# A change to a kernel

A Trainium2 kernel in raw Bass. Each change is traced through the code before it is run; then its result is given, and at the end why.

## The inputs

From the reference program:

~~~python
D_MODEL = 1024
BATCH = 1
SEQ = 512
DEPTH = 1
CHUNK = 64
CONV_CH = 512
CONV_WIDTH = 31
N_HEADS = 8
HEAD_DIM = 64
N_KV = 2
ATTN_W = N_HEADS * HEAD_DIM
IDX_HEADS = 8
IDX_DIM = 32
TOPK_MAX = 256
Q_BLOCK = 128
REL_BUCKETS = 32
REL_MAX_DIST = 128
N_GROUPS = 4
EXPERTS_PER_GROUP = 8
N_EXPERTS = N_GROUPS * EXPERTS_PER_GROUP
EXPERT_FF = 256
TOP_IN_GROUP = 2
EPS = 1e-6
SPLITS = (2 * CONV_CH, ATTN_W, N_KV * HEAD_DIM, N_KV * HEAD_DIM,
          IDX_HEADS * IDX_DIM, IDX_DIM, IDX_HEADS, D_MODEL, D_MODEL)
IN_COLS = 2 * CONV_CH + ATTN_W + 2 * N_KV * HEAD_DIM + IDX_HEADS * IDX_DIM + IDX_DIM + IDX_HEADS + 2 * D_MODEL
kernel_name = "hybrid_conv_dsa_hmoe_block"
_drawn_inputs = setup_inputs
def setup_inputs(seed: int = 0) -> dict:
    key = jax.random.key(seed)
    ks = jax.random.split(key, 24)
    nrm = lambda k, shape, scale: jax.random.normal(k, shape, jnp.float32) * scale
    D = D_MODEL
    return {
        "x": nrm(ks[0], (BATCH, SEQ, D), 1.0),
        "g_mix": 1.0 + nrm(ks[1], (DEPTH, D), 0.01),
        "w_in": nrm(ks[2], (DEPTH, D, IN_COLS), D ** -0.5),
        "conv_w": nrm(ks[3], (DEPTH, CONV_WIDTH, CONV_CH), CONV_WIDTH ** -0.5),
        "conv_b": nrm(ks[4], (DEPTH, CONV_CH), 0.01),
        "conv_ln_g": 1.0 + nrm(ks[5], (DEPTH, CONV_CH), 0.01),
        "conv_ln_b": nrm(ks[6], (DEPTH, CONV_CH), 0.01),
        "w_conv_out": nrm(ks[7], (DEPTH, CONV_CH, D), CONV_CH ** -0.5),
        "w_attn_out": nrm(ks[8], (DEPTH, ATTN_W, D), ATTN_W ** -0.5),
        "w_out": nrm(ks[9], (DEPTH, D, D), D ** -0.5),
        "rel_bias": nrm(ks[10], (REL_BUCKETS, N_HEADS), 0.5),
        "g_ffn": 1.0 + nrm(ks[11], (DEPTH, D), 0.01),
        "w_group_router": nrm(ks[12], (DEPTH, D, N_GROUPS), D ** -0.5),
        "b_group_router": nrm(ks[13], (DEPTH, N_GROUPS), 0.01),
        "w_expert_router": nrm(ks[14], (DEPTH, N_GROUPS, D, EXPERTS_PER_GROUP), D ** -0.5),
        "b_expert_router": nrm(ks[15], (DEPTH, N_GROUPS, EXPERTS_PER_GROUP), 0.01),
        "w_e_gate": nrm(ks[16], (DEPTH, N_EXPERTS, D, EXPERT_FF), D ** -0.5),
        "w_e_up": nrm(ks[17], (DEPTH, N_EXPERTS, D, EXPERT_FF), D ** -0.5),
        "w_e_down": nrm(ks[18], (DEPTH, N_EXPERTS, EXPERT_FF, D), EXPERT_FF ** -0.5),
        "g_final": 1.0 + nrm(ks[19], (D,), 0.01),
    }
def setup_inputs(seed=0):
    import zlib
    import numpy as np
    out = dict(_drawn_inputs(seed))
    spreads = {}
    factors = {'conv_ln_g': 16.42,
     'conv_ln_b': 15.753,
     'b_group_router': 23.119,
     'b_expert_router': 15.564,
     'g_final': 32.144,
     'g_mix': 3.13,
     'conv_b': 2.685,
     'g_ffn': 5.189}
    for name, (base, spread) in spreads.items():
        noise = np.random.default_rng([zlib.crc32(name.encode()), seed]).standard_normal(out[name].shape)
        drawn = base * np.exp(spread * noise) if base else spread * noise
        out[name] = __import__('jax').numpy.asarray(drawn.astype(out[name].dtype))
    for name, factor in factors.items():
        out[name] = (out[name] * factor).astype(out[name].dtype)
    return out
~~~

## The kernel

This version passes the check below. Parts that the changes do not touch are left out, as marked.

~~~python
from contextlib import ExitStack
import numpy as np
import concourse.bass as bass
from concourse import mybir
F32 = mybir.dt.float32
BF16 = mybir.dt.bfloat16
I32 = mybir.dt.int32
U32 = mybir.dt.uint32
ALU = mybir.AluOpType
ACT = mybir.ActivationFunctionType
AX = mybir.AxisListType.X
P = 128
BANK = 512
NEG = -3.0e38
MASKED = -1.0e30
EPS = 1e-6
CHUNK = 64
HEAD_DIM = 64
TOPK = 128
BIG_ROW = 4096
BUCKET_STARTS = [0, 1, 2, 3, 4, 5, 6, 7, 8, 12, 16, 23, 32, 46, 64, 91]
def bucket_runs(lowest, highest):
    ends = [s - 1 for s in BUCKET_STARTS[1:]] + [1 << 20]
    runs = []
    for k in range(15, -1, -1):
        runs.append((-ends[k], -max(BUCKET_STARTS[k], 1), 16 + k))
    for k in range(16):
        runs.append((BUCKET_STARTS[k], ends[k], k))
    clipped = [(max(a, lowest), min(b, highest), k) for a, b, k in runs]
    return [(a, b, k) for a, b, k in clipped if a <= b]
def spread(ap, axis, n):
    shape = list(ap.shape)
    shape.insert(axis, n)
    return ap.unsqueeze(axis).to_broadcast(shape)
def build(nc, x, g_mix, w_in, conv_w, conv_b, conv_ln_g, conv_ln_b, w_conv_out, w_attn_out, w_out,
          rel_bias, g_ffn, w_gr, b_gr, w_er, b_er, w_e_gate, w_e_up, w_e_down, g_final, out):
    _, T, D = x.shape
    TB = T // P
    KD = D // P
    C = conv_w.shape[2]
    CC = C // P
    TAPS = conv_w.shape[1]
    PAD = TAPS - 1
    H = rel_bias.shape[1]
    NG, EG = w_er.shape[1], w_er.shape[3]
    NE = NG * EG
    FF = w_e_gate.shape[3]
    SLOTS = 64
    PAIRS = NE // 2
    MAXT = 32
    assert PAIRS + (2 * T - PAIRS) // SLOTS < MAXT
    IH, ID = 8, 32
    LW = NG + NE
    GROUP = 4
    QI0 = 2 * C + H * HEAD_DIM + 2 * P
    KI0 = QI0 + IH * ID
    GATE0 = KI0 + ID + IH
    NSMALL = ID + IH
    h2_dram = nc.dram_tensor("h2_rows", (T, D), F32).ap()
    y_dram = nc.dram_tensor("expert_rows", (2 * T, D), F32).ap()
    bias_dram = nc.dram_tensor("bias_by_distance", (H, P, 640), F32).ap()
    with ExitStack() as ctx:
        def sb(name, shape, dt=F32):
            return ctx.enter_context(nc.sbuf_tensor(name, shape, dt))
        def sem(name):
            return ctx.enter_context(nc.semaphore(name))
        bank = [ctx.enter_context(nc.psum_tensor(f"bank{i}", [P, BANK], F32)) for i in range(8)]
        REG = 2 * 3 * 2048
# ... lines 69 to 89 left out
        gates = sb("gates", [P, 2 * KD, T])
        gA, gB = gates[:, 0:KD, :], gates[:, KD:2 * KD, :]
        h2row = gates[:, KD:2 * KD, :].rearrange("p k n -> p (k n)").rearrange("p (b n) -> p b n", b=TB)
        gflat = gates[:, :, :].rearrange("p k n -> p (k n)")
        xg = gflat[:, 0:1024]
        xTs = gflat[:, 1024:2048].rearrange("p (k n) -> p k n", k=KD)
        hid = gflat[:, 2048:2304]
        sil = gflat[:, 2304:2560]
        hidT = gflat[:, 2560:2816].rearrange("p (j n) -> p j n", j=2)
        ys = gflat[:, 2816:3840]
        yrow = gflat[:, 4096:8192].rearrange("p (u n) -> p u n", u=4)
        conv_buf = sb("conv_buf", [P, 2 * CC, T])
        yv, sT = conv_buf[:, 0:CC, :], conv_buf[:, CC:2 * CC, :]
        h2T = conv_buf
        qT = sb("qT", [P, CC, T])
        g_bc = qT[:, :, :].rearrange("p k n -> p (k n)").rearrange("p (u n) -> p u n", u=2)
        qiT = sb("qiT", [P, 2, T])
        kiT = sb("kiT", [P, T])
        vrow = sb("v_rows", [P, TB, P])
        glu = sb("glu", [P, CC, PAD + T])
        oT = glu[:, :, 0:T]
        sig = sb("sig", [P, 2, T])
        score = sb("score", [P, T])
        work = sb("work", [P, T])
        vT, wiT = work, score[0:IH, :]
        mask = sb("mask", [P, 1280])
        MOFF = [0, 128, 384, 768]
# ... lines 117 to 119 left out
        before = sb("before", [P, P], BF16)
# ... lines 121 to 125 left out
        mhalf = sb("mhalf", [P, 1])
# ... lines 127 to 146 left out
        def piece(words):
            cut[0] += words
            return gluf[:, cut[0] - words:cut[0]]
# ... lines 150 to 174 left out
        ohv = mask[:, 256:768].bitcast(BF16).rearrange("p (c u n) -> p c u n", c=2 * TB, u=2)
        inv = sb("inv", [P, MAXT])
        dst = sb("dst", [P, MAXT])
        dsti = sb("dsti", [P, MAXT], I32)
        toki = sb("toki", [P, MAXT], I32)
        sidx = sb("sidx", [P, MAXT], U32)
        gidx = sb("gidx", [P, MAXT], U32)
        carrier = sb("carrier", [P, 3])
        gi1 = sb("gi1", [P, 1], U32)
        si1 = sb("si1", [P, 1], U32)
        wts = sb("wts", [P, 2, TB])
        ld_x = [sem(f"ld_x{b}") for b in range(TB)]
        ld_rows = sem("ld_rows")
        ld_gmix = sem("ld_gmix")
        ld_relb = sem("ld_relb")
        ld_win = [sem("ld_win0"), sem("ld_win1")]
# ... lines 191 to 195 left out
        ld_gbc = sem("ld_gbc")
        st_bias = sem("st_bias")
        ld_bias = sem("ld_bias")
        st_h2 = sem("st_h2")
        ld_gu = [sem("ld_gu0"), sem("ld_gu1")]
        ld_dn = [sem("ld_dn0"), sem("ld_dn1")]
        gather_done = sem("gather_done")
        scatter_done = sem("scatter_done")
        ld_y = [sem("ld_y0"), sem("ld_y1")]
        st_out = sem("st_out")
        names = """consts_ready ss_done var_ready rstd_ready h_ready cv_mm xt_mm xt_ev g_ready proj_mm proj_ev
            glu_done conv_step vt_mm vt_ev ix_mm ix_relu ix_acc mask_ready conv_ready ln_mm yc_ready sq_ready
            lnvar_ready lnrstd_ready z_ready silu_ready co_mm co_ev bm_ready qk_mm lg_done nm_ready ex_done
            p_ready pt_mm pt_ev pv_mm ot_ev ao_mm ao_ev merged wo_mm wo_ev h2_ready x2_mm x2_ev wr_ready
            rt_mm rt_ev exp_in exp_out m_ready rank_mm oh_ready tab_mm tab_ready gu_mm silu_g hid_ready
            hidT_mm hidT_ev y_mm yev_a yev_v xg_mm xtev_a xtev_v idx_copy y_add o_ready dve_chain pool_chain
            init_mem ys_free""".split()
        S = {n: sem(n) for n in names}
        block = ctx.enter_context(nc.Block())
        group_col = [g * GROUP * P for g in range(4)] + [GATE0 + g * GROUP * P for g in range(4)]
        attn = [(b, g) for b in range(TB) for g in range(2)]
        tiles_before = [sum(b2 + 1 for b2, _ in attn[:i]) for i in range(len(attn) + 1)]
        w_in2 = w_in[0].rearrange("(p k) n -> p k n", k=KD)
        @block.sync
        def _(sp):
            for b in range(TB):
                sp.dma_start(xr[:, b, :], x[0, b * P:(b + 1) * P, :]).then_inc(ld_x[b], 16)
            for g in range(8):
                if g >= 2:
                    sp.wait_ge(S["proj_mm"], GROUP * (g - 1) + (1 if g - 2 > 3 else 0))
                sp.dma_start(win[g % 2], w_in2[:, :, group_col[g]:group_col[g] + GROUP * P])\
                    .then_inc(ld_win[g % 2], 16)
# ... lines 228 to 234 left out
            sp.wait_ge(S["mask_ready"], TB - 1)
            sp.dma_start(bias, bass.AP(bias_dram.tensor, P - 1, [[640 - 1, P], [P * 640, H], [1, T]])).then_inc(ld_bias, 16)
            sp.wait_ge(S["qk_mm"], 4 * len(attn))
            sp.dma_start(g_bc[:, 0, :], g_ffn.to_broadcast([P, D])).then_inc(ld_gbc, 16)
            sp.dma_start(g_bc[:, 1, :], g_final.rearrange("(a n) -> a n", a=1).to_broadcast([P, D]))\
                .then_inc(ld_gbc, 16)
            sp.wait_ge(S["pv_mm"], len(attn))
            sp.dma_start(wout, w_out[0].rearrange("(k p) n -> p k n", p=P)).then_inc(ld_wout, 16)
            def load_pair(slot, pair):
                for e in range(2):
                    ex = pair * 2 + e
                    for m, w in enumerate((w_e_gate, w_e_up)):
                        sp.dma_start(w_gu[slot][:, e, m, :, :],
                                     w[0, bass.ds(ex, 1)].rearrange("a (p k) f -> p (a k) f", k=KD))\
                            .then_inc(ld_gu[slot], 16)
            def load_down(slot, pair):
                for e in range(2):
                    ex = pair * 2 + e
                    sp.dma_start(w_dn[slot][:, e, :, :],
                                 w_e_down[0, bass.ds(ex, 1)].rearrange("a (p j) n -> p (a j) n", j=2))\
                        .then_inc(ld_dn[slot], 16)
            sp.wait_ge(S["ao_mm"], KD)
            load_pair(0, 0)
            load_down(0, 0)
            sp.wait_ge(S["wo_mm"], 2 * TB)
            load_pair(1, 1)
            load_down(1, 1)
            for b in range(TB):
                sp.wait_ge(S["h2_ready"], b + 1)
                sp.dma_start(h2_dram[b * P:(b + 1) * P, :], h2row[:, b, :]).then_inc(st_h2, 16)
            sp.wait_ge(S["tab_ready"], 1)
            with sp.Fori(1, PAIRS // 2) as i:
                for slot in range(2):
                    used = sp.value_load(tab[0:1, bass.ds(2 * i - 1 + slot, 1)], min_val=1, max_val=MAXT)
                    sp.wait_ge(S["gu_mm"], used)
                    load_pair(slot, 2 * i + slot)
                    sp.wait_ge(S["y_mm"], 2 * used)
                    load_down(slot, 2 * i + slot)
            tiles = sp.value_load(tab[0:1, PAIRS:PAIRS + 1], min_val=PAIRS, max_val=MAXT - 1)
            sp.wait_ge(scatter_done, tiles * 16)
            for b in range(TB):
                if b >= 2:
                    sp.wait_ge(S["y_add"], 2 * (b - 1))
                for c in range(2):
                    sp.dma_start(yrow[:, 2 * (b % 2) + c, :], y_dram[c * T + b * P:c * T + (b + 1) * P, :])\
                        .then_inc(ld_y[b % 2], 16)
# ... lines 281 to 285 left out
        def _(pool):
            g = nc.gpsimd
            done = [0]
            def link(ins):
                done[0] += 1
                ins.then_inc(S["pool_chain"], 1)
                pool.wait_ge(S["pool_chain"], done[0])
            for name in ("proj_ev", "hid_ready", "hidT_mm", "hidT_ev", "yev_a", "yev_v", "ys_free"):
                pool.sem_inc(S[name], 1)
            g.memset(mhalf[:], -0.5)
            link(g.memset(ident[:], 0.0))
            link(g.affine_select(out=ident[:], in_=ident[:], compare_op=ALU.not_equal, fill=1.0, base=0,
                                 pattern=[[-1, P]], channel_multiplier=1))
            g.memset(ones[:], 1.0)
# ... lines 300 to 302 left out
            g.memset(ones_b[:], 1.0).then_inc(S["consts_ready"], 1)
            pool.wait_ge(S["consts_ready"], 1)
            for b in range(TB):
                pool.wait_ge(S["var_ready"], b + 1)
                g.tensor_tensor(rs[:, 0, b:b + 1], ss[:, 0, b:b + 1], mhalf[:], ALU.pow)\
                    .then_inc(S["rstd_ready"], 1)
# ... lines 309 to 313 left out
                   allow_small_or_imprecise_dtypes=True)
            g.iota(half32[:], pattern=[[0, PAIRS], [32, 2]], base=0, channel_multiplier=0,
                   allow_small_or_imprecise_dtypes=True)
            g.iota(rev[:], pattern=[[-1, EG]], base=EG, channel_multiplier=0, allow_small_or_imprecise_dtypes=True)
            link(g.memset(mask[:, 0:P], 0.0))
            g.memset(mask[0:CHUNK, CHUNK:P], MASKED).then_inc(S["consts_ready"], 1)
            pool.wait_ge(S["lnvar_ready"], 1)
            g.tensor_tensor(work[:], score[:], mhalf[:].to_broadcast([P, T]), ALU.pow).then_inc(S["lnrstd_ready"], 1)
            pool.wait_ge(ld_bias, 16)
            pool.wait_ge(S["consts_ready"], 2)
            for i, (b, gr) in enumerate(attn):
                n = P * (b + 1)
                if b and gr == 0:
                    pool.wait_ge(S["mask_ready"], b)
                for r in range(4):
                    at_ = 4 * i + r
                    if at_ >= 2:
                        pool.wait_ge(S["lg_done"], at_ - 1)
                    m0 = T - n
                    g.tensor_tensor(bm[:, at_ % 2, 0:n], bias[:, 4 * gr + r, m0:T], mask[:, MOFF[b]:MOFF[b] + n],
                                    ALU.add).then_inc(S["bm_ready"], 1)
            for b in range(TB):
                pool.wait_ge(S["var_ready"], TB + b + 1)
                g.tensor_tensor(rs[:, 1, b:b + 1], ss[:, 1, b:b + 1], mhalf[:], ALU.pow)\
                    .then_inc(S["rstd_ready"], 1)
            pool.wait_ge(S["merged"], KD)
            pool.wait_ge(S["wo_mm"], 2 * TB)
            g.memset(xg, 0.0).then_inc(S["init_mem"], 1)
            pool.wait_ge(S["init_mem"], 1)
            pool.wait_ge(st_h2, 16 * TB)
            pool.wait_ge(S["tab_ready"], 2)
            def hold(n, free=None):
                ins = g.tensor_tensor(carrier[:, n:n + 1], mhalf[:], mhalf[:], ALU.add)
                if free is not None:
                    ins.then_inc(free, 1)
            last_token = pool.to_reg(T - 1)
            last_row = pool.to_reg(2 * T - 1)
            def gather(t):
                g.tensor_copy(gi1[:], gidx[:, bass.ds(t, 1)]).then_inc(S["idx_copy"], 1)
                pool.wait_ge(S["idx_copy"], 2 * t + 1)
                g.indirect_dma_start(out=xg, out_offset=None, in_=h2_dram,
                                     in_offset=bass.IndirectOffsetOnAxis(ap=gi1[:], axis=0),
                                     bounds_check=last_token, oob_is_err=False).then_inc(gather_done, 16)
            tiles = pool.value_load(tab[0:1, PAIRS:PAIRS + 1], min_val=PAIRS, max_val=MAXT - 1)
            gather(0)
            with pool.Fori(0, tiles) as t:
                pool.wait_ge(S["xg_mm"], 2 * t + 2)
                pool.wait_ge(gather_done, 16 * t + 16)
                g.tensor_copy(si1[:], sidx[:, bass.ds(t, 1)]).then_inc(S["idx_copy"], 1)
                g.tensor_copy(gi1[:], gidx[:, bass.ds(t + 1, 1)]).then_inc(S["idx_copy"], 1)
                pool.wait_ge(S["idx_copy"], 2 * t + 3)
                hold(0)
                g.indirect_dma_start(out=xg, out_offset=None, in_=h2_dram,
                                     in_offset=bass.IndirectOffsetOnAxis(ap=gi1[:], axis=0),
                                     bounds_check=last_token, oob_is_err=False).then_inc(gather_done, 16)
                pool.wait_ge(S["yev_a"], t + 2)
                pool.wait_ge(S["yev_v"], t + 2)
                hold(1)
                g.indirect_dma_start(out=y_dram, out_offset=bass.IndirectOffsetOnAxis(ap=si1[:], axis=0),
                                     in_=ys, in_offset=None,
                                     bounds_check=last_row, oob_is_err=False).then_inc(scatter_done, 16)
                pool.wait_ge(scatter_done, 16 * t + 16)
                hold(2, S["ys_free"])
            pool.wait_ge(gather_done, tiles * 16 + 16)
            for b in range(TB):
                pool.wait_ge(S["var_ready"], 2 * TB + b + 1)
                g.tensor_tensor(rs[:, 2, b:b + 1], ss[:, 2, b:b + 1], mhalf[:], ALU.pow)\
                    .then_inc(S["rstd_ready"], 1)
        @block.tensor
        def _(pe):
# ... lines 384 to 391 left out
            def transpose_rows(rows, ready, mm_sem, ev_sem, n0):
                for b in range(TB):
                    pe.wait_ge(ready, n0 + b + 1)
                    view = rows[:, b, :].rearrange("p (q k) -> p k q", k=KD)
                    for kh in range(2):
                        n = 2 * b + kh
                        if n >= 2:
                            pe.wait_ge(ev_sem, n - 1)
                        for kk in range(4):
                            last = tr(bank[6 + n % 2][:, kk * P:(kk + 1) * P], view[:, 4 * kh + kk, :], ident[:])
                        last.then_inc(mm_sem, 1)
            transpose_rows(hrow, S["h_ready"], S["xt_mm"], S["xt_ev"], 0)
            pe.wait_ge(S["xt_ev"], 2 * TB)
            def project(j, parity, w):
                pe.wait_ge(S["proj_ev"], j + 1)
                m = w.shape[2]
                for k in range(KD):
                    last = mm(bank[parity][0:m, :], w[:, k, :], hT[:, k, :], start=(k == 0), stop=(k == KD - 1))
                last.then_inc(S["proj_mm"], 1)
            pe.wait_ge(S["proj_ev"], 2)
            with pe.Fori(0, 2) as i:
                for slot in range(2):
# ... lines 414 to 417 left out
            project(16, 0, wsm)
            pe.wait_ge(S["proj_ev"], 19)
            for b in range(TB):
                last = tr(bank[7][:, b * IH:(b + 1) * IH], wiT[:, b * P:(b + 1) * P], ident[0:IH, 0:IH])
# ... lines 422 to 458 left out
            def logits(i):
                b, gr = attn[i]
                n = P * (b + 1)
                for r in range(4):
                    h = 4 * gr + r
                    lo = HEAD_DIM * (h % 2)
                    if i:
                        pe.wait_ge(S["lg_done"], 4 * (i - 1) + r + 1)
                    mm(bank[2 + r][:, 0:n], qT[lo:lo + HEAD_DIM, h // 2, b * P:(b + 1) * P],
                       kT[lo:lo + HEAD_DIM, gr, 0:n], start=True, stop=True).then_inc(S["qk_mm"], 1)
# ... lines 469 to 502 left out
            for m in range(2 * TB):
# ... lines 504 to 506 left out
                for k in range(KD):
                    if m == 0:
                        pe.wait_ge(S["merged"], k + 1)
                    last = mm(bank[2 + m % 4][:], gA[:, k, b * P:(b + 1) * P], wout[:, k, hf * BANK:(hf + 1) * BANK],
                              start=(k == 0), stop=(k == KD - 1))
                last.then_inc(S["wo_mm"], 1)
            transpose_rows(h2row, S["h2_ready"], S["x2_mm"], S["x2_ev"], 0)
            pe.wait_ge(S["wr_ready"], 1)
# ... lines 515 to 530 left out
            for cc in range(2 * TB):
                for hf in range(2):
                    last = mm(bank[4][64 * hf:64 * hf + 64, 0:2 * MAXT], ohlo[:, cc, :],
                              ohv[:, cc, :, hf * MAXT:(hf + 1) * MAXT], start=(cc == 0), stop=(cc == 2 * TB - 1))
            last.then_inc(S["tab_mm"], 1)
            def transpose_tile(t):
                pe.wait_ge(gather_done, 16 * t + 16)
                view = xg.rearrange("p (q k) -> p k q", k=KD)
                for kh in range(2):
                    for kk in range(4):
                        last = tr(bank[6 + kh][:, kk * P:(kk + 1) * P], view[:, 4 * kh + kk, :], ident[:])
                    last.then_inc(S["xg_mm"], 1)
            pe.wait_ge(S["x2_ev"], 2 * TB)
            transpose_tile(0)
            with pe.Fori(0, PAIRS // 2) as i:
                for slot in range(2):
                    first = pe.value_load(tab[0:1, bass.ds(2 * i + slot, 1)], min_val=0, max_val=MAXT - 1)
                    end = pe.value_load(tab[0:1, bass.ds(2 * i + (slot + 1), 1)], min_val=1, max_val=MAXT - 1)
                    with pe.Fori(first, end) as t:
                        pe.wait_ge(ld_gu[slot], 64 * i + 64)
                        pe.wait_ge(S["xtev_a"], t + 1)
                        pe.wait_ge(S["xtev_v"], t + 1)
                        pe.wait_ge(S["hid_ready"], t + 1)
                        for k in range(KD):
                            for e in range(2):
# ... lines 556 to 558 left out
                        transpose_tile(t + 1)
                        pe.wait_ge(S["hid_ready"], t + 2)
                        pe.wait_ge(S["hidT_ev"], t + 1)
                        view = hid.rearrange("p (q j) -> p j q", j=2)
                        for j in range(2):
                            last = tr(bank[1][:, j * P:(j + 1) * P], view[:, j, :], ident[:])
                        last.then_inc(S["hidT_mm"], 1)
                        pe.wait_ge(S["hidT_ev"], t + 2)
                        pe.wait_ge(S["yev_a"], t + 1)
                        pe.wait_ge(S["yev_v"], t + 1)
                        pe.wait_ge(ld_dn[slot], 32 * i + 32)
                        for n in range(2):
# ... lines 571 to 577 left out
        def _(act):
# ... lines 579 to 599 left out
            for j in range(4):
                act.wait_ge(S["proj_mm"], j + 1)
                a(glu[:, j, PAD:PAD + T], bank[j % 2][:], ACT.Copy).then_inc(S["proj_ev"], 1)
            for c in range(4):
                act.wait_ge(S["proj_mm"], 5 + c)
                if c >= 2:
                    act.wait_ge(S["glu_done"], c - 1)
                a(sig[:, c % 2, :], bank[c % 2][:], ACT.Sigmoid).then_inc(S["proj_ev"], 1)
            for j in range(4):
                act.wait_ge(S["proj_mm"], 9 + j)
                a(qT[:, j, :], bank[j % 2][:], ACT.Copy, scale=HEAD_DIM ** -0.5).then_inc(S["proj_ev"], 1)
            act.wait_ge(S["proj_mm"], 13)
            for gr in range(2):
                for lo in range(2):
                    last = a(kT[64 * lo:64 * lo + 64, gr, :], bank[0][64 * gr:64 * gr + 64, :], ACT.Copy)
            last.then_inc(S["proj_ev"], 1)
            act.wait_ge(S["proj_mm"], 14)
            a(vT[:], bank[1][:], ACT.Copy).then_inc(S["proj_ev"], 1)
            for j in range(2):
                act.wait_ge(S["proj_mm"], 15 + j)
                a(qiT[:, j, :], bank[j][:], ACT.Copy).then_inc(S["proj_ev"], 1)
            act.wait_ge(S["proj_mm"], 17)
            for i in range(4):
                a(kiT[32 * i:32 * i + 32, :], bank[0][0:ID, :], ACT.Copy)
            a(wiT, bank[0][ID:ID + IH, :], ACT.Copy).then_inc(S["proj_ev"], 1)
            act.wait_ge(S["vt_mm"], 1)
            a(wi[:, :, :].rearrange("p b h -> p (b h)"), bank[7][:, 0:TB * IH], ACT.Copy,
              scale=float(ID * IH) ** -0.5).then_inc(S["vt_ev"], 1)
            act.wait_ge(S["vt_mm"], 2)
            a(vrow[:, :, :].rearrange("p b n -> p (b n)"), bank[6][:], ACT.Copy).then_inc(S["vt_ev"], 1)
            act.wait_ge(S["xt_mm"], 2 * TB)
            for b in range(1, TB):
# ... lines 632 to 637 left out
            with act.Fori(0, 2) as i:
                for q in range(8):
                    act.wait_ge(S["proj_mm"], 8 * i + (18 + q))
                    a(gflat[:, bass.ds((8 * i + q) * T, T)], bank[(q + 1) % 2][:], ACT.Sigmoid)\
                        .then_inc(S["proj_ev"], 1)
            for c in range(CC):
                act.wait_ge(S["yc_ready"], c + 1)
                a(sT[:, c, :], yv[:, c, :], ACT.Square).then_inc(S["sq_ready"], 1)
            for c in range(CC):
                act.wait_ge(S["z_ready"], c + 1)
                a(sT[:, c, :], yv[:, c, :], ACT.Silu, scale=cv[:, c, TAPS + 1:TAPS + 2],
                  bias=cv[:, c, TAPS + 2:TAPS + 3]).then_inc(S["silu_ready"], 1)
            def exps(i):
                n = P * (attn[i][0] + 1)
                act.wait_ge(S["nm_ready"], i + 1)
                for r in range(4):
                    last = a(prob[i % 2][:, r, 0:n], prob[i % 2][:, r, 0:n], ACT.Exp, bias=nm[:, i % 2, r:r + 1],
                             accum_out=sm[:, i % 2, r:r + 1])
                last.then_inc(S["ex_done"], 1)
            exps(0)
            for i, (b, gr) in enumerate(attn):
# ... lines 659 to 672 left out
            for n in range(2 * TB):
                act.wait_ge(S["x2_mm"], n + 1)
                b, kh = n // 2, n % 2
                a(h2T[:, 4 * kh:4 * kh + 4, b * P:(b + 1) * P],
                  bank[6 + n % 2][:].rearrange("p (k n) -> p k n", k=4), ACT.Copy).then_inc(S["x2_ev"], 1)
            act.wait_ge(S["rt_mm"], 1)
            a(lgT, bank[0][0:LW, :], ACT.Copy).then_inc(S["rt_ev"], 1)
            act.wait_ge(S["exp_in"], 1)
            a(gw[:, 1, :, 0:NG], gw[:, 0, :, 0:NG], ACT.Exp).then_inc(S["exp_out"], 1)
            act.wait_ge(S["exp_in"], 2)
            a(gs[:, 8, :], gs[:, 7, :], ACT.Exp).then_inc(S["exp_out"], 1)
            act.wait_ge(S["tab_ready"], 1)
            act.wait_ge(S["wo_mm"], 2 * TB)
            def rows_T(t):
                act.wait_ge(S["xg_mm"], 2 * t + 1)
                a(xTs[:, 0:4, :].rearrange("p k n -> p (k n)"), bank[6][:], ACT.Copy).then_inc(S["xtev_a"], 1)
            tiles = act.value_load(tab[0:1, PAIRS:PAIRS + 1], min_val=PAIRS, max_val=MAXT - 1)
            rows_T(0)
            with act.Fori(0, tiles) as t:
                act.wait_ge(S["gu_mm"], t + 1)
                act.wait_ge(S["hid_ready"], t + 1)
                a(sil, bank[0][:, 0:FF], ACT.Silu).then_inc(S["silu_g"], 1)
                rows_T(t + 1)
                act.wait_ge(S["y_mm"], 2 * t + 2)
                act.wait_ge(S["ys_free"], t + 1)
                a(ys[:, BANK:2 * BANK], bank[3][:], ACT.Copy).then_inc(S["yev_a"], 1)
            for b in range(TB):
                act.wait_ge(S["y_add"], 2 * b + 2)
                a(conv_buf[:, 2 * b:2 * b + 2, :].rearrange("p k n -> p (k n)"), xr[:, b, :], ACT.Square,
                  accum_out=ss[:, 2, b:b + 1]).then_inc(S["ss_done"], 1)
        @block.vector
        def _(dve):
            v = nc.vector
            done = [0]
            def link(ins):
                done[0] += 1
                ins.then_inc(S["dve_chain"], 1)
                dve.wait_ge(S["dve_chain"], done[0])
            def mean_square(which, b):
                dve.wait_ge(S["ss_done"], TB * which + b + 1)
                v.tensor_scalar(ss[:, which, b:b + 1], ss[:, which, b:b + 1], 1.0 / D, EPS, ALU.mult, ALU.add)\
                    .then_inc(S["var_ready"], 1)
                dve.wait_ge(S["rstd_ready"], TB * which + b + 1)
            dve.wait_ge(ld_gmix, 16)
            def hT_out(n):
                dve.wait_ge(S["xt_mm"], n + 1)
                b, kh = n // 2, n % 2
                v.tensor_tensor(hT[:, 4 * kh:4 * kh + 4, b * P:(b + 1) * P],
                                bank[6 + n % 2][:].rearrange("p (k n) -> p k n", k=4),
                                spread(gmix[:, 4 * kh:4 * kh + 4], 2, P), ALU.mult).then_inc(S["xt_ev"], 1)
# ... lines 723 to 736 left out
            for c in range(CC):
                dve.wait_ge(S["proj_ev"], 7 + c)
                v.tensor_tensor(glu[:, c, PAD:PAD + T], glu[:, c, PAD:PAD + T], sig[:, c % 2, :], ALU.mult)\
                    .then_inc(S["glu_done"], 1)
            dve.wait_ge(S["glu_done"], CC)
            TAPU = 3
            for c0 in range(0, CC, 2):
                base = c0 // 2 * 2 * TAPS
                for c in (c0, c0 + 1):
                    v.tensor_scalar(yv[:, c, :], glu[:, c, 0:T], cv[:, c, 0:1], cv[:, c, TAPS:TAPS + 1],
                                    ALU.mult, ALU.add).then_inc(S["conv_step"], 1)
                with dve.Fori(0, (TAPS - 1) // TAPU) as i:
                    for u in range(TAPU):
                        for c in (c0, c0 + 1):
                            dve.wait_ge(S["conv_step"], i * (2 * TAPU) + (base + 2 * u + (c - c0) + 1))
                            v.scalar_tensor_tensor(yv[:, c, :], glu[:, c, bass.ds(i * TAPU + (u + 1), T)],
                                                   cv[:, c, bass.ds(i * TAPU + (u + 1), 1)], yv[:, c, :],
                                                   ALU.mult, ALU.add).then_inc(S["conv_step"], 1)
            dve.wait_ge(S["conv_step"], CC * TAPS)
            link(v.memset(m8[:], 0.0))
# ... lines 757 to 780 left out
            for c in range(CC):
                v.scalar_tensor_tensor(yv[:, c, :], bank[6][:], -1.0 / C, yv[:, c, :], ALU.mult, ALU.add)\
                    .then_inc(S["yc_ready"], 1)
            dve.wait_ge(S["ln_mm"], 2)
            dve.wait_ge(S["mask_ready"], TB - 1)
            v.tensor_scalar(score[:], bank[7][:], 1.0 / C, EPS, ALU.mult, ALU.add).then_inc(S["lnvar_ready"], 1)
            dve.wait_ge(S["lnrstd_ready"], 1)
            for c in range(CC):
                v.tensor_tensor(yv[:, c, :], yv[:, c, :], work[:], ALU.mult).then_inc(S["z_ready"], 1)
            for n in range(KD):
                dve.wait_ge(S["co_mm"], n + 1)
                v.tensor_tensor(gA[:, n, :], gA[:, n, :], bank[n % 2][:], ALU.mult).then_inc(S["co_ev"], 1)
            def logits_out(i):
                n = P * (attn[i][0] + 1)
                if i >= 2:
                    dve.wait_ge(S["pt_mm"], tiles_before[i - 1])
                for r in range(4):
                    dve.wait_ge(S["qk_mm"], 4 * i + r + 1)
                    dve.wait_ge(S["bm_ready"], 4 * i + r + 1)
                    v.tensor_tensor_reduce(out=prob[i % 2][:, r, 0:n], in0=bank[2 + r][:, 0:n],
                                           in1=bm[:, r % 2, 0:n], scale=1.0, scalar=NEG, op0=ALU.add, op1=ALU.max,
                                           accum_out=mx[:, i % 2, r:r + 1]).then_inc(S["lg_done"], 1)
                dve.wait_ge(S["lg_done"], 4 * i + 4)
                v.tensor_scalar(nm[:, i % 2, :], mx[:, i % 2, :], -1.0, None, ALU.mult).then_inc(S["nm_ready"], 1)
            def outputs_out(i):
                b, gr = attn[i]
                dve.wait_ge(S["pv_mm"], i + 1)
                v.tensor_copy(oT[:, 2 * gr:2 * gr + 2, b * P:(b + 1) * P],
                              bank[i % 2][:, 0:2 * P].rearrange("p (j n) -> p j n", j=2)).then_inc(S["ot_ev"], 1)
            logits_out(0)
            for i, (b, gr) in enumerate(attn):
                n = P * (b + 1)
                dve.wait_ge(S["ex_done"], i + 1)
                link(v.reciprocal(ri[:, i % 2, :], sm[:, i % 2, :]))
                for r in range(4):
# ... lines 816 to 823 left out
            for n in range(KD):
                dve.wait_ge(S["ao_mm"], n + 1)
                v.tensor_tensor(gB[:, n, :], gB[:, n, :], bank[n % 2][:], ALU.mult).then_inc(S["ao_ev"], 1)
                dve.wait_ge(S["ao_ev"], n + 1)
                v.tensor_tensor(gA[:, n, :], gA[:, n, :], gB[:, n, :], ALU.add).then_inc(S["merged"], 1)
            dve.wait_ge(ld_router, 64)
            v.tensor_copy(wr[:, :, 0:NG], wr_g[:])
# ... lines 831 to 835 left out
            def residual(b):
                for hf in range(2):
                    m = 2 * b + hf
                    dve.wait_ge(S["wo_mm"], m + 1)
                    v.tensor_tensor(xr[:, b, hf * BANK:(hf + 1) * BANK], xr[:, b, hf * BANK:(hf + 1) * BANK],
                                    bank[2 + m % 4][:], ALU.add).then_inc(S["wo_ev"], 1)
# ... lines 842 to 852 left out
            def first_max(val, d, mxo, eqw, one, n):
                link(v.tensor_reduce(mxo, val, AX, ALU.max))
                link(v.tensor_tensor(d, val, spread(mxo, 2, n), ALU.subtract))
                link(v.scalar_tensor_tensor(eqw, d, 0.0, spread(rev[:, EG - n:EG], 1, TB), ALU.is_equal, ALU.mult))
                link(v.tensor_reduce(gs[:, 0, :], eqw, AX, ALU.max))
                link(v.tensor_tensor(one, eqw, spread(gs[:, 0, :], 2, n), ALU.is_equal))
# ... lines 859 to 873 left out
            for b in range(1, TB):
                link(v.tensor_tensor(Mpre[:, b, :], Mpre[:, b - 1, :], Mb[:, b - 1, :], ALU.add))
            v.tensor_tensor(Mtot, Mpre[:, TB - 1, :], Mb[:, TB - 1, :], ALU.add).then_inc(S["m_ready"], 1)
            dve.wait_ge(S["exp_out"], 2)
            link(v.tensor_reduce(gs[:, 4, :], gw[:, 1, :, 0:NG], AX, ALU.add))
# ... lines 879 to 890 left out
            link(v.memset(tab[:, 0:1], 0))
            v.tensor_copy(tab[:, 1:PAIRS + 1], tend[:]).then_inc(S["tab_ready"], 1)
            link(v.tensor_tensor(nseg[:], tend[:], nseg[:], ALU.subtract))
            link(v.tensor_tensor(hib[:].rearrange("p (q e) -> p q e", e=2), spread(nseg[:], 2, 2),
# ... lines 895 to 913 left out
            link(v.tensor_copy(dst[:], bank[4][:, MAXT:2 * MAXT]))
            link(v.tensor_tensor(dst[:], bank[4][:, 0:MAXT], dst[:], ALU.add))
            link(v.tensor_scalar(dst[:], dst[:], -1.0, 0.0, ALU.add, ALU.max))
            link(v.tensor_copy(dsti[:], dst[:]))
            link(v.tensor_scalar(toki[:], dsti[:], T - 1, None, ALU.bitwise_and))
            link(v.tensor_tensor(sidx[:], dst[:], inv[:], ALU.add))
            v.tensor_tensor(gidx[:], toki[:], inv[:], ALU.add).then_inc(S["tab_ready"], 1)
            def rows_T(t):
                dve.wait_ge(S["xg_mm"], 2 * t + 2)
                v.tensor_copy(xTs[:, 4:8, :].rearrange("p k n -> p (k n)"), bank[7][:]).then_inc(S["xtev_v"], 1)
            dve.wait_ge(S["tab_ready"], 2)
            tiles = dve.value_load(tab[0:1, PAIRS:PAIRS + 1], min_val=PAIRS, max_val=MAXT - 1)
            rows_T(0)
            with dve.Fori(0, tiles) as t:
                dve.wait_ge(S["silu_g"], t + 1)
                dve.wait_ge(S["hidT_mm"], t + 1)
                v.tensor_tensor(hid, sil, bank[0][:, FF:2 * FF], ALU.mult).then_inc(S["hid_ready"], 1)
                rows_T(t + 1)
                dve.wait_ge(S["hidT_mm"], t + 2)
                v.tensor_copy(hidT[:, :, :].rearrange("p j n -> p (j n)"), bank[1][:, 0:2 * P])\
                    .then_inc(S["hidT_ev"], 1)
                dve.wait_ge(S["y_mm"], 2 * t + 1)
                dve.wait_ge(S["ys_free"], t + 1)
                v.tensor_copy(ys[:, 0:BANK], bank[2][:]).then_inc(S["yev_v"], 1)
            for b in range(TB):
                dve.wait_ge(ld_y[b % 2], 32 * (b // 2) + 32)
                for c in range(2):
                    v.scalar_tensor_tensor(xr[:, b, :], yrow[:, 2 * (b % 2) + c, :], wts[:, c, b:b + 1], xr[:, b, :],
                                           ALU.mult, ALU.add).then_inc(S["y_add"], 1)
                    dve.wait_ge(S["y_add"], 2 * b + c + 1)
            for b in range(TB):
# ... lines 945 to 947 left out
_INS = ["x", "g_mix", "w_in", "conv_w", "conv_b", "conv_ln_g", "conv_ln_b", "w_conv_out", "w_attn_out", "w_out",
        "rel_bias", "g_ffn", "w_group_router", "b_group_router", "w_expert_router", "b_expert_router",
        "w_e_gate", "w_e_up", "w_e_down", "g_final"]
def kernel(**inputs):
# ... lines 952 to 955 left out
    for name in _INS:
        a = np.ascontiguousarray(inputs[name])
        arrays[f"in_{name}"] = a
        args.append(nc.dram_tensor(f"in_{name}", a.shape, mybir.dt.from_np(a.dtype), kind="ExternalInput").ap())
    shape = tuple(inputs["x"].shape)
    args.append(nc.dram_tensor("out_0", shape, F32, kind="ExternalOutput").ap())
# ... lines 962 to 965 left out
~~~

## The check

Each version is built for the chip and then run in the instruction-level simulator with its race detector on. The run must end, and the outputs must be finite and agree with the reference within bounds. A version can fail by a data race, a semaphore race, a deadlock, NaN or inf, wrong values, a read of memory that it has not written, or a refusal by the build. The simulator fills memory that was never written with NaN and refuses most reads of bytes that still belong to an earlier tile.

## Change 1, to the kernel above

~~~diff
--- before.py
+++ after.py
@@ -47,6 +47,7 @@
     FF = w_e_gate.shape[3]
     SLOTS = 64
     PAIRS = NE // 2
+    RING = 4
     MAXT = 32
     assert PAIRS + (2 * T - PAIRS) // SLOTS < MAXT
     IH, ID = 8, 32
@@ -96,11 +97,12 @@
         hid = gflat[:, 2048:2304]
         sil = gflat[:, 2304:2560]
         hidT = gflat[:, 2560:2816].rearrange("p (j n) -> p j n", j=2)
-        ys = gflat[:, 2816:3840]
-        yrow = gflat[:, 4096:8192].rearrange("p (u n) -> p u n", u=4)
+        ring = gflat[:, 4096:8192].rearrange("p (u n) -> p u n", u=RING)
+        yrow = ring
         conv_buf = sb("conv_buf", [P, 2 * CC, T])
         yv, sT = conv_buf[:, 0:CC, :], conv_buf[:, CC:2 * CC, :]
         h2T = conv_buf
+        ys = conv_buf[:, 0:4, :].rearrange("p (u k) n -> p u (k n)", u=2)
         qT = sb("qT", [P, CC, T])
         g_bc = qT[:, :, :].rearrange("p k n -> p (k n)").rearrange("p (u n) -> p u n", u=2)
         qiT = sb("qiT", [P, 2, T])
@@ -178,10 +180,10 @@
         dsti = sb("dsti", [P, MAXT], I32)
         toki = sb("toki", [P, MAXT], I32)
         sidx = sb("sidx", [P, MAXT], U32)
-        gidx = sb("gidx", [P, MAXT], U32)
-        carrier = sb("carrier", [P, 3])
-        gi1 = sb("gi1", [P, 1], U32)
-        si1 = sb("si1", [P, 1], U32)
+        gidx = sb("gidx", [P, MAXT + RING + 1], U32)
+        carrier = sb("carrier", [P, 5])
+        gi1 = sb("gi1", [P, RING], U32)
+        si1 = sb("si1", [P, 2], U32)
         wts = sb("wts", [P, 2, TB])
         ld_x = [sem(f"ld_x{b}") for b in range(TB)]
         ld_rows = sem("ld_rows")
@@ -199,17 +201,17 @@
         st_h2 = sem("st_h2")
         ld_gu = [sem("ld_gu0"), sem("ld_gu1")]
         ld_dn = [sem("ld_dn0"), sem("ld_dn1")]
-        gather_done = sem("gather_done")
-        scatter_done = sem("scatter_done")
+        gathered = [sem(f"gathered{u}") for u in range(RING)]
+        scattered = [sem("scattered0"), sem("scattered1")]
         ld_y = [sem("ld_y0"), sem("ld_y1")]
         st_out = sem("st_out")
         names = """consts_ready ss_done var_ready rstd_ready h_ready cv_mm xt_mm xt_ev g_ready proj_mm proj_ev
             glu_done conv_step vt_mm vt_ev ix_mm ix_relu ix_acc mask_ready conv_ready ln_mm yc_ready sq_ready
-            lnvar_ready lnrstd_ready z_ready silu_ready co_mm co_ev bm_ready qk_mm lg_done nm_ready ex_done
+            lnvar_ready lnstd_ready z_ready silu_ready co_mm co_ev bm_ready qk_mm lg_done nm_ready ex_done
             p_ready pt_mm pt_ev pv_mm ot_ev ao_mm ao_ev merged wo_mm wo_ev h2_ready x2_mm x2_ev wr_ready
             rt_mm rt_ev exp_in exp_out m_ready rank_mm oh_ready tab_mm tab_ready gu_mm silu_g hid_ready
             hidT_mm hidT_ev y_mm yev_a yev_v xg_mm xtev_a xtev_v idx_copy y_add o_ready dve_chain pool_chain
-            init_mem ys_free""".split()
+            ys_free xg_ready sidx_copy""".split()
         S = {n: sem(n) for n in names}
         block = ctx.enter_context(nc.Block())
         group_col = [g * GROUP * P for g in range(4)] + [GATE0 + g * GROUP * P for g in range(4)]
@@ -271,7 +273,8 @@
                     sp.wait_ge(S["y_mm"], 2 * used)
                     load_down(slot, 2 * i + slot)
             tiles = sp.value_load(tab[0:1, PAIRS:PAIRS + 1], min_val=PAIRS, max_val=MAXT - 1)
-            sp.wait_ge(scatter_done, tiles * 16)
+            for n in range(2):
+                sp.wait_ge(scattered[n], ((tiles + (1 - n)) // 2) * 16)
             for b in range(TB):
                 if b >= 2:
                     sp.wait_ge(S["y_add"], 2 * (b - 1))
@@ -290,7 +293,7 @@
                 done[0] += 1
                 ins.then_inc(S["pool_chain"], 1)
                 pool.wait_ge(S["pool_chain"], done[0])
-            for name in ("proj_ev", "hid_ready", "hidT_mm", "hidT_ev", "yev_a", "yev_v", "ys_free"):
+            for name in ("proj_ev", "hid_ready", "hidT_mm", "hidT_ev", "yev_a", "yev_v", "ys_free", "ys_free"):
                 pool.sem_inc(S[name], 1)
             g.memset(mhalf[:], -0.5)
             link(g.memset(ident[:], 0.0))
@@ -317,8 +320,6 @@
             g.iota(rev[:], pattern=[[-1, EG]], base=EG, channel_multiplier=0, allow_small_or_imprecise_dtypes=True)
             link(g.memset(mask[:, 0:P], 0.0))
             g.memset(mask[0:CHUNK, CHUNK:P], MASKED).then_inc(S["consts_ready"], 1)
-            pool.wait_ge(S["lnvar_ready"], 1)
-            g.tensor_tensor(work[:], score[:], mhalf[:].to_broadcast([P, T]), ALU.pow).then_inc(S["lnrstd_ready"], 1)
             pool.wait_ge(ld_bias, 16)
             pool.wait_ge(S["consts_ready"], 2)
             for i, (b, gr) in enumerate(attn):
@@ -336,11 +337,8 @@
                 pool.wait_ge(S["var_ready"], TB + b + 1)
                 g.tensor_tensor(rs[:, 1, b:b + 1], ss[:, 1, b:b + 1], mhalf[:], ALU.pow)\
                     .then_inc(S["rstd_ready"], 1)
-            pool.wait_ge(S["merged"], KD)
-            pool.wait_ge(S["wo_mm"], 2 * TB)
-            g.memset(xg, 0.0).then_inc(S["init_mem"], 1)
-            pool.wait_ge(S["init_mem"], 1)
             pool.wait_ge(st_h2, 16 * TB)
+            pool.wait_ge(S["x2_mm"], 2 * TB)
             pool.wait_ge(S["tab_ready"], 2)
             def hold(n, free=None):
                 ins = g.tensor_tensor(carrier[:, n:n + 1], mhalf[:], mhalf[:], ALU.add)
@@ -348,33 +346,49 @@
                     ins.then_inc(free, 1)
             last_token = pool.to_reg(T - 1)
             last_row = pool.to_reg(2 * T - 1)
-            def gather(t):
-                g.tensor_copy(gi1[:], gidx[:, bass.ds(t, 1)]).then_inc(S["idx_copy"], 1)
-                pool.wait_ge(S["idx_copy"], 2 * t + 1)
-                g.indirect_dma_start(out=xg, out_offset=None, in_=h2_dram,
-                                     in_offset=bass.IndirectOffsetOnAxis(ap=gi1[:], axis=0),
-                                     bounds_check=last_token, oob_is_err=False).then_inc(gather_done, 16)
+            def gather(t, u):
+                g.tensor_copy(gi1[:, u:u + 1], gidx[:, bass.ds(t, 1)] if not isinstance(t, int) else gidx[:, t:t + 1])\
+                    .then_inc(S["idx_copy"], 1)
+                pool.wait_ge(S["idx_copy"], t + 1)
+                hold(0)
+                g.indirect_dma_start(out=ring[:, u, :], out_offset=None, in_=h2_dram,
+                                     in_offset=bass.IndirectOffsetOnAxis(ap=gi1[:, u:u + 1], axis=0),
+                                     bounds_check=last_token, oob_is_err=False).then_inc(gathered[u], 16)
             tiles = pool.value_load(tab[0:1, PAIRS:PAIRS + 1], min_val=PAIRS, max_val=MAXT - 1)
-            gather(0)
-            with pool.Fori(0, tiles) as t:
-                pool.wait_ge(S["xg_mm"], 2 * t + 2)
-                pool.wait_ge(gather_done, 16 * t + 16)
-                g.tensor_copy(si1[:], sidx[:, bass.ds(t, 1)]).then_inc(S["idx_copy"], 1)
-                g.tensor_copy(gi1[:], gidx[:, bass.ds(t + 1, 1)]).then_inc(S["idx_copy"], 1)
-                pool.wait_ge(S["idx_copy"], 2 * t + 3)
-                hold(0)
-                g.indirect_dma_start(out=xg, out_offset=None, in_=h2_dram,
-                                     in_offset=bass.IndirectOffsetOnAxis(ap=gi1[:], axis=0),
-                                     bounds_check=last_token, oob_is_err=False).then_inc(gather_done, 16)
-                pool.wait_ge(S["yev_a"], t + 2)
-                pool.wait_ge(S["yev_v"], t + 2)
-                hold(1)
-                g.indirect_dma_start(out=y_dram, out_offset=bass.IndirectOffsetOnAxis(ap=si1[:], axis=0),
-                                     in_=ys, in_offset=None,
-                                     bounds_check=last_row, oob_is_err=False).then_inc(scatter_done, 16)
-                pool.wait_ge(scatter_done, 16 * t + 16)
-                hold(2, S["ys_free"])
-            pool.wait_ge(gather_done, tiles * 16 + 16)
+            for u in range(RING):
+                gather(u, u)
+            pool.wait_ge(gathered[0], 16)
+            g.tensor_copy(xg, ring[:, 0, :]).then_inc(S["xg_ready"], 1)
+            pool.wait_ge(S["xg_ready"], 1)
+            gather(RING, 0)
+            with pool.Fori(0, MAXT // RING) as i:
+                for q in range(RING):
+                    t = RING * i + q
+                    u = (q + 1) % RING
+                    with pool.If(t < tiles):
+                        pool.wait_ge(gathered[u], 16 * i + (16 if u else 32))
+                        pool.wait_ge(S["xg_mm"], 2 * t + 2)
+                        hold(3)
+                        g.tensor_copy(xg, ring[:, u, :]).then_inc(S["xg_ready"], 1)
+                        pool.wait_ge(S["xg_ready"], t + 2)
+                        hold(4)
+                        gather(t + (RING + 1), u)
+                        g.tensor_copy(si1[:, q % 2:q % 2 + 1], sidx[:, bass.ds(t, 1)]).then_inc(S["sidx_copy"], 1)
+                        pool.wait_ge(S["sidx_copy"], t + 1)
+                        pool.wait_ge(S["yev_a"], t + 2)
+                        pool.wait_ge(S["yev_v"], t + 2)
+                        hold(1)
+                        g.indirect_dma_start(out=y_dram,
+                                             out_offset=bass.IndirectOffsetOnAxis(ap=si1[:, q % 2:q % 2 + 1], axis=0),
+                                             in_=ys[:, q % 2, :], in_offset=None,
+                                             bounds_check=last_row, oob_is_err=False).then_inc(scattered[q % 2], 16)
+                        if q:
+                            pool.wait_ge(scattered[(q - 1) % 2], 32 * i + 16 * ((q + 1) // 2))
+                            hold(2, S["ys_free"])
+                        else:
+                            with pool.If(i > 0):
+                                pool.wait_ge(scattered[1], 32 * i)
+                                hold(2, S["ys_free"])
             for b in range(TB):
                 pool.wait_ge(S["var_ready"], 2 * TB + b + 1)
                 g.tensor_tensor(rs[:, 2, b:b + 1], ss[:, 2, b:b + 1], mhalf[:], ALU.pow)\
@@ -534,7 +548,7 @@
                               ohv[:, cc, :, hf * MAXT:(hf + 1) * MAXT], start=(cc == 0), stop=(cc == 2 * TB - 1))
             last.then_inc(S["tab_mm"], 1)
             def transpose_tile(t):
-                pe.wait_ge(gather_done, 16 * t + 16)
+                pe.wait_ge(S["xg_ready"], t + 1)
                 view = xg.rearrange("p (q k) -> p k q", k=KD)
                 for kh in range(2):
                     for kk in range(4):
@@ -643,6 +657,8 @@
             for c in range(CC):
                 act.wait_ge(S["yc_ready"], c + 1)
                 a(sT[:, c, :], yv[:, c, :], ACT.Square).then_inc(S["sq_ready"], 1)
+            act.wait_ge(S["lnvar_ready"], 1)
+            a(work[:], score[:], ACT.Sqrt).then_inc(S["lnstd_ready"], 1)
             for c in range(CC):
                 act.wait_ge(S["z_ready"], c + 1)
                 a(sT[:, c, :], yv[:, c, :], ACT.Silu, scale=cv[:, c, TAPS + 1:TAPS + 2],
@@ -695,7 +711,7 @@
                 rows_T(t + 1)
                 act.wait_ge(S["y_mm"], 2 * t + 2)
                 act.wait_ge(S["ys_free"], t + 1)
-                a(ys[:, BANK:2 * BANK], bank[3][:], ACT.Copy).then_inc(S["yev_a"], 1)
+                a(ys[:, t % 2, BANK:2 * BANK], bank[3][:], ACT.Copy).then_inc(S["yev_a"], 1)
             for b in range(TB):
                 act.wait_ge(S["y_add"], 2 * b + 2)
                 a(conv_buf[:, 2 * b:2 * b + 2, :].rearrange("p k n -> p (k n)"), xr[:, b, :], ACT.Square,
@@ -784,7 +800,12 @@
             dve.wait_ge(S["ln_mm"], 2)
             dve.wait_ge(S["mask_ready"], TB - 1)
             v.tensor_scalar(score[:], bank[7][:], 1.0 / C, EPS, ALU.mult, ALU.add).then_inc(S["lnvar_ready"], 1)
-            dve.wait_ge(S["lnrstd_ready"], 1)
+            dve.wait_ge(S["lnstd_ready"], 1)
+            link(v.reciprocal(work[:], work[:]))
+            link(v.tensor_tensor(score[:], score[:], work[:], ALU.mult))
+            link(v.tensor_tensor(score[:], score[:], work[:], ALU.mult))
+            link(v.tensor_scalar(score[:], score[:], -0.5, 1.5, ALU.mult, ALU.add))
+            link(v.tensor_tensor(work[:], score[:], work[:], ALU.mult))
             for c in range(CC):
                 v.tensor_tensor(yv[:, c, :], yv[:, c, :], work[:], ALU.mult).then_inc(S["z_ready"], 1)
             for n in range(KD):
@@ -917,7 +938,8 @@
             link(v.tensor_copy(dsti[:], dst[:]))
             link(v.tensor_scalar(toki[:], dsti[:], T - 1, None, ALU.bitwise_and))
             link(v.tensor_tensor(sidx[:], dst[:], inv[:], ALU.add))
-            v.tensor_tensor(gidx[:], toki[:], inv[:], ALU.add).then_inc(S["tab_ready"], 1)
+            link(v.memset(gidx[:, MAXT:MAXT + RING + 1], BIG_ROW))
+            v.tensor_tensor(gidx[:, 0:MAXT], toki[:], inv[:], ALU.add).then_inc(S["tab_ready"], 1)
             def rows_T(t):
                 dve.wait_ge(S["xg_mm"], 2 * t + 2)
                 v.tensor_copy(xTs[:, 4:8, :].rearrange("p k n -> p (k n)"), bank[7][:]).then_inc(S["xtev_v"], 1)
@@ -934,7 +956,7 @@
                     .then_inc(S["hidT_ev"], 1)
                 dve.wait_ge(S["y_mm"], 2 * t + 1)
                 dve.wait_ge(S["ys_free"], t + 1)
-                v.tensor_copy(ys[:, 0:BANK], bank[2][:]).then_inc(S["yev_v"], 1)
+                v.tensor_copy(ys[:, t % 2, 0:BANK], bank[2][:]).then_inc(S["yev_v"], 1)
             for b in range(TB):
                 dve.wait_ge(ld_y[b % 2], 32 * (b // 2) + 32)
                 for c in range(2):
~~~

### Trace

1. Hunks in order.
 - `RING = 4` is added.
 - `ring = gflat[:, 4096:8192]`, `yrow = ring`; `ys` becomes two 1024-word buffers in `conv_buf[:, 0:4, :]`.
 - `gidx` is 37 wide, `carrier` 5, `gi1` 4, `si1` 2.
 - `gather_done` and `scatter_done` become `gathered[0..3]` and `scattered[0..1]`; names gain `xg_ready`, `sidx_copy`, `lnstd_ready`.
 - SP's final wait covers both `scattered` semaphores.
 - `ys_free` is seeded with 2.
 - Pool loses the `lnvar_ready` wait and the `pow`.
 - Pool loses the `merged` and `wo_mm` waits and the `xg` memset, and gains a wait for `x2_mm`.
 - The Pool tile loop is rewritten with ring gathers, a copy into `xg`, double-buffered scatters and `If` blocks; its closing gather wait is gone.
 - PE waits on `xg_ready`.
 - ACT computes `Sqrt` of `score`.
 - ACT and DVE write `ys[:, t % 2, ...]`.
 - DVE does a reciprocal and a Newton step.
 - DVE fills `gidx[:, 32:37]`.

2. LayerNorm values. `score` holds v and ACT writes sqrt(v) into `work`. DVE makes r = 1/sqrt(v), then v*r, v*r*r, 1.5 - 0.5*v*r*r, and times r. That is a Newton step for v^-0.5. Every step is linked. ACT reads `score` before `lnstd_ready`, and DVE overwrites it after. Values are sound and each operand is fp32 in SBUF.

3. Could ACT's new wait form a cycle? ACT finishes all `sq_ready` increments before waiting for `lnvar_ready`. DVE needs `ln_mm` 2, which those squares feed, and `yc_ready` precedes in DVE's order. No cycle appears in the printed lines.

4. The removed Pool wait on `lnvar_ready` also stood before the first `bm` write. `bm` now follows `ld_bias`, `consts_ready`, `mask_ready` and `lg_done`. `ld_bias` follows `mask_ready` 3 on SP. The storage behind `bm` and `bias` is left out, so whether another reader was covered by the old wait cannot be decided here.

5. Start of the ring. `h2row` occupies exactly the ring words. Its readers are the stores (`st_h2`, 64) and PE's transposes (`x2_mm`, 8), and both are waited for. `xg` lies in `gA`, read by the output matmuls, which PE completes before the transposes, so `x2_mm` covers them. Rows that a gather skips keep finite `h2row` data, and the whole of `xg` is written by the copy, so the removed memset leaves nothing unwritten.

6. Indices. Gathers 0 to 4 make `idx_copy` 5; `gather(t+5)` makes it t+6 and waits for t+6. At `tiles` <= 31 the largest column is 30+5 = 35, and with t = 31 it is 36, inside 37. Columns 32 to 36 hold 4096, beyond `last_token` 511.

7. Gather counts.
 - First trip, t=0, u=1: waits `gathered[1]` 16, which is tile 1; copies; issues tile 5.
 - t=3, u=0: waits `gathered[0]` 32, tiles 0 and 4.
 - Middle, i=1, q=0, t=4, u=1: waits 32, tiles 1 and 5.
 Each semaphore has one gather in flight, so no count mixes. The copy waits for `xg_mm` 2t+2, so tile t has been transposed. PE's `transpose_tile(t+1)` waits for `xg_ready` t+2. At t=tiles-1 Pool supplies tiles+1, which PE's last call needs. `gather(t+5, u)` overwrites its slot only after `xg_ready` t+2. In steady state this is ordered.

8. Scatter counts.
 - t=0: no release.
 - t=1: `scattered[0]` 16, scatter 0.
 - t=2: `scattered[1]` 16, scatter 1.
 - t=3: `scattered[0]` 32.
 - t=4: `scattered[1]` 32.
 - t=5: `scattered[0]` 48.
 ACT and DVE at t=2 need `ys_free` 3, given at t=1 after scatter 0 has landed in full. The buffers are safe, and so is `si1`, whose column was freed one trip before.

9. `ys` in `conv_buf` overlaps `h2T`. Its writers wait for `y_mm`, and PE finished the router matmuls earlier. ACT's final squares reach these words only after `y_add`, which follows `ld_y` and SP's `scattered` waits. For tiles=17, SP waits 9*16 and 8*16, which is right. The index `t % 2` in an engine register depends on the builder and is left there.

10. Are two scatters to `y_dram` now unordered? At t=1 scatter 1 is issued, and only then is `scattered[0]` 16 awaited. The old code waited each scatter out. Their real rows are distinct if `dst` is a unique slot per valid entry, with padding pushed out of range by `inv`; those lines are partly left out. The bytes should not coincide, but both operands name the whole `y_dram`, so a detector that takes the access pattern would report a write pair.

11. What is in flight at the end of the loop? At t=tiles-1 Pool waits for tile `tiles` and issues tile tiles+4. Gathers tiles+1 to tiles+4, one in each of the four slots, have no `gathered` wait: `pool.wait_ge(gather_done, tiles * 16 + 16)` is gone and no `gathered` wait replaces it. For tiles=17 these are 18 to 21, in slots 2, 3, 0 and 1.

12. Who touches those words next? SP, after the two `scattered` waits, issues `dma_start(yrow[:, 2 * (b % 2) + c, :], ...)`, and `yrow` is `ring`. All four slots are written by b=0 and b=1, then read by DVE. In the old code the gather target was `xg` and did not overlap `yrow`. So the change creates write against write with no `gathered` wait on any path to SP.

13. Does the scatter's completion cover it? The final scatter is issued after gather tiles+4. The Trainium skill's page "DMA: Bandwidth & Descriptors" calls the semaphore write strongly ordered after earlier writes of the same SDMA engine, yet it says that two DMAs on one queue are not ordered for an author and that the completion semaphore is the ordering to rely on. Also, those gathers should have only out-of-range indices, so they may write no row. The values would then come out right, while the declared destination still overlaps the SP loads without a synchronised order.

14. Weighing. Counts, wrap and values hold. No deadlock was found. Two unordered pairs remain: overlapping scatters on `y_dram`, met first at t=1, and the undrained gathers against `yrow`. Both depend on whether the detector judges declared operands or actual rows. A pass would rest on out-of-range rows and distinct destinations. The forecast is a data race, with a clean pass as the main alternative.

Verdict before the run: it fails with a data race (chance of passing: 32 in 100).

### Result

The version passed the check.

## Why change 1 passed

A near version failed with a data race:

~~~text
RaceCondition: Single-core race (core 0)
WRITE(gates) without proper synchronization with prior op READ(gates) that updates st_h2 to 16, but this WRITE only waited on st_h2 >= 0. The prior op is SDMA packets on HWDGE queue of SP (qSPDynamicHW) engines 0,1,2,3,4,5,6,7,8,9,10,11,12,13,14,15 (#31 on engine 0).
Prior Instruction I-99 :  SP DMACopy wait:S[h2_ready]>=1 out=[dt.float32@h2_rows_set:[[1024, 128], [1, 1024]]] in=[dt.float32@gates_set+4096:[[8192, 128], [1, 1024]]] queue=qSPDynamicHW mode=Copy oob_is_err=True cce_op=AluOpType.bypass single_packet=False ant_dge_precooked=True  update:S[st_h2]+=16
[cut]
~~~

From that version to this one:

~~~diff
--- before.py
+++ after.py
@@ -212,5 +212,5 @@
             rt_mm rt_ev exp_in exp_out m_ready rank_mm oh_ready tab_mm tab_ready gu_mm silu_g hid_ready
             hidT_mm hidT_ev y_mm yev_a yev_v xg_mm xtev_a xtev_v idx_copy y_add o_ready dve_chain pool_chain
-            init_mem ys_free xg_ready sidx_copy""".split()
+            ys_free xg_ready sidx_copy""".split()
         S = {n: sem(n) for n in names}
         block = ctx.enter_context(nc.Block())
@@ -338,9 +338,6 @@
                 g.tensor_tensor(rs[:, 1, b:b + 1], ss[:, 1, b:b + 1], mhalf[:], ALU.pow)\
                     .then_inc(S["rstd_ready"], 1)
-            pool.wait_ge(S["merged"], KD)
-            pool.wait_ge(S["wo_mm"], 2 * TB)
-            g.memset(ring, 0.0).then_inc(S["init_mem"], 1)
-            pool.wait_ge(S["init_mem"], 1)
             pool.wait_ge(st_h2, 16 * TB)
+            pool.wait_ge(S["x2_mm"], 2 * TB)
             pool.wait_ge(S["tab_ready"], 2)
             def hold(n, free=None):
~~~

The easiest place to break is the new `ring`: `gflat[:, 4096:8192]` is the same storage as `h2row`, which SP stores to `h2_dram` and PE transposes. The passing version waits for both readers before the first gather: `pool.wait_ge(st_h2, 16 * TB)` (64) and `pool.wait_ge(S["x2_mm"], 2 * TB)` (8).

The near version ran `g.memset(ring, 0.0)` above the `st_h2` wait, behind only `merged` and `wo_mm`. Neither says anything about the stores. The message names that pair: a write of `gates` that waited on `st_h2 >= 0`, against I-99, a store reading at `gates_set+4096`. Removing the memset is harmless, since gather-skipped rows keep `h2row` data. The lines that write it are left out, but the stores and the transposes have already read it behind `h2_ready`. In the original, the memset covered only `xg`, `gflat[:, 0:1024]`, outside `h2row`.

The later conflict with `yrow` has a likely protection. Gather tiles+4 is issued before the last scatter, and SP waits for every scatter. The Trainium skill's "DMA: Bandwidth & Descriptors" says that SWDGE posts +1 from all 16 engines and that each increment lands after that engine's earlier writes. The deciding rule for the near fault comes from the message and code: reuse by another engine must wait for the completion of every earlier reader.

On a chip. No chip run of this version is shown, and a pass in the simulator leaves that open.

The trace in hindsight. Step 5 visited the right place and closed it correctly. The forecast went wrong in steps 10 to 14.

Step 13 had the strongly ordered increment in hand and set it aside with the warning about two unordered DMAs. That warning concerns a dependent DMA with no completion wait. Here SP waits for the full counts of `scattered[0]` and `scattered[1]`, and the last scatter follows every gather on Pool. The missing `gathered` wait of steps 11 and 12 is real, but it did not establish the conclusion of steps 13 and 14 that the pair has no synchronised order. How the checker itself ordered or discounted this pair is not shown.

Step 10 assumed that a detector might compare the whole declared `y_dram`. It named no rule for that, while finding the real rows distinct if the partly omitted index lines hold. The passing version does issue a scatter before the previous one is awaited, and it has no `gathered` wait before the `yrow` loads; neither was reported. Step 14 ranked these possibilities above a pass without a pair of real bytes left unordered.

To carry over. When a gather ring takes over storage that a DMA store and a transpose still read, check that every first write, initial memsets included, comes after both readers' completion waits. For undrained SWDGE gathers, check whether a later SWDGE transfer's full completion count, which the next writer awaits, already covers their writes.
